# A change to a kernel

A Trainium2 kernel in Tile. Each change is traced through the code before it is run; then its result is given, and at the end why.

## The reference

~~~python
import jax, jax.numpy as jnp
from jax import lax
import numpy as np
D_MODEL = 1024
BATCH = 1
SEQ = 1024
DEPTH = 1
GRID_W = 64
D_MIX = D_MODEL
D_CONV = D_MIX // 2
D_ATTN = D_MIX - D_CONV
HEAD_DIM = 64
N_HEADS = D_ATTN // HEAD_DIM
CONV_WIDTH = 31
NA_ROWS = 8
NA_COLS = 16
D_FF = -(-8 * D_MODEL // (3 * 256)) * 256
D_IN = 2 * D_CONV + 3 * D_ATTN
EPS = 1e-6
kernel_name = "hybrid_conformer_conv_neighbourhood_attn_block"
def rms_norm(x, g):
    xf = x.astype(jnp.float32)
    y = xf * lax.rsqrt(jnp.mean(xf * xf, axis=-1, keepdims=True) + EPS)
    return (y * g.astype(jnp.float32)).astype(x.dtype)
def layer_norm(x, g, b):
    xf = x.astype(jnp.float32)
    mu = jnp.mean(xf, axis=-1, keepdims=True)
    xc = xf - mu
    y = xc * lax.rsqrt(jnp.mean(xc * xc, axis=-1, keepdims=True) + EPS)
    return (y * g.astype(jnp.float32) + b.astype(jnp.float32)).astype(x.dtype)
def conformer_conv(a, gate, dw_kernel, dw_bias, ln_g, ln_b):
    u = a * jax.nn.sigmoid(gate)
    pad = CONV_WIDTH // 2
    y = lax.conv_general_dilated(
        u, dw_kernel[:, None, :], window_strides=(1,), padding=[(pad, pad)],
        dimension_numbers=("NWC", "WIO", "NWC"), feature_group_count=u.shape[-1])
    y = y + dw_bias
    y = layer_norm(y, ln_g, ln_b)
    return jax.nn.silu(y)
def neighbourhood_attention(q, k, v, rpb):
    B, S, H, Dh = q.shape
    rows = S // GRID_W
    kh = min(NA_ROWS, rows)
    kw = NA_COLS
    qg = q.reshape(B, rows, GRID_W, H, Dh)
    kg = k.reshape(B, rows, GRID_W, H, Dh)
    vg = v.reshape(B, rows, GRID_W, H, Dh)
    cols = jnp.arange(GRID_W)
    col_start = jnp.clip(cols - kw // 2, 0, GRID_W - kw)
    col_idx = col_start[:, None] + jnp.arange(kw)[None, :]
    col_bias_idx = col_idx - cols[:, None] + (NA_COLS - 1)
    scale = Dh ** -0.5
    def row_block(r):
        row_start = jnp.clip(r - kh // 2, 0, rows - kh)
        q_r = lax.dynamic_index_in_dim(qg, r, axis=1, keepdims=False)
        k_rows = lax.dynamic_slice_in_dim(kg, row_start, kh, axis=1)
        v_rows = lax.dynamic_slice_in_dim(vg, row_start, kh, axis=1)
        k_win = k_rows[:, :, col_idx]
        v_win = v_rows[:, :, col_idx]
        s = jnp.einsum("bqhd,brqchd->bhqrc", q_r, k_win,
                       preferred_element_type=jnp.float32) * scale
        row_bias_idx = row_start + jnp.arange(kh) - r + (NA_ROWS - 1)
        bias = rpb[:, row_bias_idx][:, :, col_bias_idx]
        s = s + jnp.transpose(bias, (0, 2, 1, 3))[None].astype(jnp.float32)
        p = jax.nn.softmax(s, axis=(-2, -1))
        return jnp.einsum("bhqrc,brqchd->bqhd", p.astype(v_win.dtype), v_win)
    out = lax.map(row_block, jnp.arange(rows))
    return jnp.moveaxis(out, 0, 1).reshape(B, S, H * Dh)
def setup_inputs(seed: int = 0) -> dict:
    key = jax.random.key(seed)
    ks = jax.random.split(key, 16)
    f32 = jnp.float32
    n = lambda k, shape, s: (jax.random.normal(k, shape, f32) * s).astype(f32)
    return {
        "x": n(ks[0], (BATCH, SEQ, D_MODEL), 1.0),
        "norm1_g": 1.0 + n(ks[1], (DEPTH, D_MODEL), 0.02),
        "w_in": n(ks[2], (DEPTH, D_MODEL, D_IN), D_MODEL ** -0.5),
        "q_norm_g": 1.0 + n(ks[3], (DEPTH, HEAD_DIM), 0.02),
        "k_norm_g": 1.0 + n(ks[4], (DEPTH, HEAD_DIM), 0.02),
        "rpb": n(ks[5], (DEPTH, N_HEADS, 2 * NA_ROWS - 1, 2 * NA_COLS - 1), 0.1),
        "dw_kernel": n(ks[6], (DEPTH, CONV_WIDTH, D_CONV), CONV_WIDTH ** -0.5),
        "dw_bias": n(ks[7], (DEPTH, D_CONV), 0.02),
        "conv_ln_g": 1.0 + n(ks[8], (DEPTH, D_CONV), 0.02),
        "conv_ln_b": n(ks[9], (DEPTH, D_CONV), 0.02),
        "w_out": n(ks[10], (DEPTH, D_MIX, D_MODEL), D_MIX ** -0.5),
        "norm2_g": 1.0 + n(ks[11], (DEPTH, D_MODEL), 0.02),
        "w_gate": n(ks[12], (DEPTH, D_MODEL, D_FF), D_MODEL ** -0.5),
        "w_up": n(ks[13], (DEPTH, D_MODEL, D_FF), D_MODEL ** -0.5),
        "w_down": n(ks[14], (DEPTH, D_FF, D_MODEL), D_FF ** -0.5),
    }
def reference(x, norm1_g, w_in, q_norm_g, k_norm_g, rpb, dw_kernel, dw_bias,
              conv_ln_g, conv_ln_b, w_out, norm2_g, w_gate, w_up, w_down):
    B, S, _ = x.shape
    splits = [D_CONV, 2 * D_CONV, 2 * D_CONV + D_ATTN, 2 * D_CONV + 2 * D_ATTN]
    for l in range(DEPTH):
        h = rms_norm(x, norm1_g[l])
        z = h @ w_in[l]
        a, gate, q, k, v = jnp.split(z, splits, axis=-1)
        conv_out = conformer_conv(a, gate, dw_kernel[l], dw_bias[l],
                                  conv_ln_g[l], conv_ln_b[l])
        q = rms_norm(q.reshape(B, S, N_HEADS, HEAD_DIM), q_norm_g[l])
        k = rms_norm(k.reshape(B, S, N_HEADS, HEAD_DIM), k_norm_g[l])
        v = v.reshape(B, S, N_HEADS, HEAD_DIM)
        attn_out = neighbourhood_attention(q, k, v, rpb[l])
        mix = jnp.concatenate([conv_out, attn_out], axis=-1)
        x = x + mix @ w_out[l]
        h = rms_norm(x, norm2_g[l])
        x = x + (jax.nn.silu(h @ w_gate[l]) * (h @ w_up[l])) @ w_down[l]
    return x
_drawn_inputs = setup_inputs
def setup_inputs(seed=0):
    import zlib
    import numpy as np
    out = dict(_drawn_inputs(seed))
    spreads = {}
    factors = {'norm1_g': 5.151,
     'q_norm_g': 8.0,
     'k_norm_g': 8.0,
     'rpb': 5.783,
     'dw_bias': 11.391,
     'conv_ln_g': 19.796,
     'conv_ln_b': 19.197,
     'norm2_g': 4.093}
    for name, (base, spread) in spreads.items():
        noise = np.random.default_rng([zlib.crc32(name.encode()), seed]).standard_normal(out[name].shape)
        drawn = base * np.exp(spread * noise) if base else spread * noise
        out[name] = __import__('jax').numpy.asarray(drawn.astype(out[name].dtype))
    for name, factor in factors.items():
        out[name] = (out[name] * factor).astype(out[name].dtype)
    return out
~~~

## The kernel

This version passes the check below. Parts that the changes do not touch are left out, as marked.

~~~python
import numpy as np
import concourse.bass as bass
import concourse.tile as tile
from concourse import bacc, bass_utils, mybir
F32 = mybir.dt.float32
F32R = mybir.dt.float32r
AF = mybir.ActivationFunctionType
OP = mybir.AluOpType
PSUM = bass.MemoryType.PSUM
P = 128
D = 1024
S = 1024
KB = D // P
# ... lines 14 to 17 left out
FF = 2816
FB = FF // P
EPS = 1e-6
NEG = -1e30
GW = 64
AR = (11, 12)
SIDE = (16, 17, 18, 19, 20, 21, 22)
WIN = ((0, 23), (8, 31), (24, 31), (40, 24))
NCOL = (23, 31, 24)
def layout(v):
    f = {k: np.asarray(a)[0] for k, a in v.items()}
# ... lines 29 to 35 stand in the diff
        f["dw_kernel"].reshape(CW, 4, P).transpose(2, 1, 0).reshape(P, 4 * CW),
        f["dw_bias"].reshape(4, P).T,
        f["conv_ln_g"].reshape(4, P).T,
        f["conv_ln_b"].reshape(4, P).T,
        np.concatenate([f["q_norm_g"]] * 2)[:, None],
        np.concatenate([f["k_norm_g"]] * 2)[:, None],
        f["norm2_g"].reshape(KB, P).T,
    ], axis=1)
    xt = f["x"].T.reshape(4, 2, P, 2, 512).transpose(3, 0, 2, 1, 4)
    out = {
        "x": f["x"],
        "xp": f["x"].reshape(2, 8, 4, 16, D).transpose(4, 0, 2, 3, 1).reshape(KB, P, S),
        "xt": xt,
        "xa": np.concatenate([xt[0, 0, :, 0, :256], f["norm1_g"][:2 * P].reshape(2, P).T], axis=1),
# ... lines 50 to 56 stand in the diff
    }
    return {k: np.ascontiguousarray(a) for k, a in out.items()}
def body(tc, a):
    from contextlib import ExitStack
    with ExitStack() as ctx:
        build(ctx, tc, a)
def build(ctx, tc, a):
# ... lines 64 to 68 left out
    dr = ctx.enter_context(tc.tile_pool(name="dr", bufs=1, space=bass.MemoryType.DRAM))
    def T(tag, shape, bufs, name, dt=F32):
        return sb.tile(shape, dt, tag=tag, bufs=bufs, name=name)
    def G(name, dt=F32):
        return T("G", [P, 1024], 21, name, dt)
    def R(name):
        return T("R", [P, 1024], 4, name)
    def H(name, dt=F32):
        return T("H", [P, 4096], 7, name, dt)
# ... lines 78 to 84 stand in the diff
        return ps.tile([P, 512], F32, tag="tp", bufs=2, name=name)
    def cv(name):
        return ps.tile([P, 1024], F32, tag="cv", bufs=1, name=name)
    def split(hi, lo, src, sub=(pool,)):
        act.copy(hi, src)
        n = src.shape[-1] // len(sub)
        for i, eng in enumerate(sub):
            sl = slice(i * n, (i + 1) * n)
            eng.tensor_tensor(*[w[..., sl] for w in (lo, src, hi.bitcast(F32))], OP.subtract)
    def mac(acc, l, r, start, stop):
        (lh, ll), (rh, rl) = l, r
        pe.matmul(acc, lh, rh, start=start, stop=False, skip_group_check=True)
        pe.matmul(acc, lh, rl, start=False, stop=False, skip_group_check=True)
        pe.matmul(acc, ll, rh, start=False, stop=stop, skip_group_check=True)
    def lr(w):
        return w[:, :512], w[:, 512:]
    woven = []
    def weave():
        if woven:
            woven.pop(0)()
    def unravel():
        while woven:
# ... lines 107 to 109 left out
    def want(src, name, dst, sub=(pool,)):
        chunks.append((src, name, dst, sub))
    def issue():
        if pos[0] < len(chunks):
            src, name, _, _ = chunks[pos[0]]
            if pos[0] not in raws:
                raws[pos[0]] = R(name + "r")
            d = raws[pos[0]]
            if len(src.shape) == 3:
                d = d.rearrange("p (k m) -> p k m", k=src.shape[1])
            sl = slice(512 if name == "wk0" else 0, None)
            nc.sync.dma_start(d[:, sl], src[:, sl])
            pos[0] += 1
    def take(n=1, ahead=True):
        for _ in range(n):
            i = pos[1]
            while pos[0] <= i:
                issue()
            _, _, dst, sub = chunks[i]
            hi, lo = dst()
            split(hi, lo, raws.pop(i), sub)
# ... lines 131 to 133 left out
    def take_parts(jobs, n=4, sub=pool):
# ... lines 135 to 137 left out
        def part(o):
            sl = slice(o, o + w)
            split(hi[:, sl], lo[:, sl], raws[i][:, sl], (sub,))
            if o + w == 1024:
                raws.pop(i)
# ... lines 143 to 145 left out
    def g_pair(name, into):
        def dst():
            hl = (G(name + "h", F32R), G(name + "l", F32R))
# ... lines 149 to 174 left out
    def wo_dst(d, k0):
        def dst():
# ... lines 177 to 181 left out
            else:
                hl = (G(f"wo{d}{k0}h", F32R), G(f"wo{d}{k0}l", F32R))
# ... lines 184 to 194 left out
    def load_x(t):
        x_t[t] = G(f"x{t}")
        nc.sync.dma_start(x_t[t], a["x"][t * P:(t + 1) * P, :])
    def load_xt(h, kp, sl):
        if (h, kp) not in xr:
            xr[h, kp] = G(f"xt{h}{kp}").rearrange("p (k s) -> p k s", s=512)
        ks = slice(1, 2) if (h, kp, sl) == (0, 0, FIRST) else slice(0, 2)
        nc.sync.dma_start(xr[h, kp][:, ks, sl], a["xt"][h, kp][:, ks, sl])
    xr[0, 0] = G("xt00").rearrange("p (k s) -> p k s", s=512)
    raws[0] = R("wk0r")
    ones = ST("ones")[:, :P]
    ident = T("ident", [P, P], 1, "ident")
    par = T("par", [P, 154], 1, "par")
    one = T("one", [P, 1], 1, "one")
# ... lines 209 to 217 left out
    g1 = par[:, 0:8]
    dwk = par[:, 8:132].rearrange("p (c t) -> p c t", t=CW)
    dwb, lng, lnb = par[:, 132:136], par[:, 136:140], par[:, 140:144]
    qg, kg, g2 = par[:, 144:145], par[:, 145:146], par[:, 146:154]
    eps = T("eps", [P, 1], 1, "eps")
# ... lines 223 to 226 left out
    pool.memset(ones, 1.0)
    run_up = tp("up")
    for _ in range(9):
        pe.matmul(run_up[:, :P], ones, ones, start=True, stop=True)
    pool.affine_select(ident, ones, pattern=[[-1, P]], compare_op=OP.is_equal, fill=0.0,
                       base=0, channel_multiplier=1)
    qgs = T("qgs", [P, 1], 1, "qgs")
# ... lines 234 to 239 stand in the diff
        act.activation(sd, ss, AF.Sqrt, bias=eps, scale=scale)
        r = SM(name + "r", n)
        dve.reciprocal(r, sd)
        return r
    r1 = T("r1", [P, 8], 1, "r1")
    def h_split(h, k, sl):
        src, g = xr[h, k // 2][:, k % 2, sl], g1[:, k:k + 1]
        if (h, sl) == (0, FIRST) and k < 2:
            g = xa[:, 256 + k:257 + k]
            if k == 0:
                src = xa[:, :256]
        hi, lo = [w[:, k, sl] for w in hT[h]]
        act.activation(hi, src, AF.Copy, scale=g)
        dve.scalar_tensor_tensor(lo, src, g, hi.bitcast(F32), OP.mult, OP.subtract)
    def bn_sum(t, ss=None):
        st, mv = T("bn", [P, 2, 6], 2, f"sb{t}"), SM(f"sv{t}", 2)
        ss = SM(f"s1{t}", 1) if ss is None else ss
# ... lines 257 to 259 left out
        dve.scalar_tensor_tensor(ss, mv[:, 0:1], mv[:, 0:1], mv[:, 1:2], OP.mult, OP.add)
        return ss, 1.0
    def sq_sum(t, ss=None):
        ss = SM(f"s1{t}", 1) if ss is None else ss
# ... lines 264 to 267 left out
    def root1(t, ss, scale):
        n = ss.shape[-1]
        sd = SM(f"sd1{t}", n)
        act.activation(sd, ss, AF.Sqrt, bias=eps, scale=scale)
        dve.reciprocal(r1[:, t:t + n], sd)
    rb = []
    def r_rows(h):
        if not rb:
            rb.append(G("rb"))
# ... lines 277 to 280 left out
    def nat(n, t, bank=mm):
        z = bank(f"z{n}{t}")
        h, o = divmod(t * P, 512)
        for k in range(KB):
            mac(z, [q[:, k, o:o + P] for q in hT[h]],
                [q[:, (k % 2) * 512:(k % 2) * 512 + 512] for q in wn[n][k // 2]], k == 0, k == KB - 1)
# ... lines 287 to 293 left out
    def channel_sum(c):
        if c == 1:
            cs.append(G("cs"))
        if c > 0:
            pool.tensor_tensor(cs[0], u[0][0] if c == 1 else cs[0], u[c][0], OP.add)
    def sum_split(h):
        if h == 0:
            cr.extend([G("crh", F32R), G("crl", F32R), ST("onesr", F32R)[:, :P]])
            dve.tensor_scalar(cr[2], ident, 0.0, 1.0, op0=OP.mult, op1=OP.add)
        split(*[w[:, h * 512:(h + 1) * 512] for w in cr[:2] + cs])
    def conv_taps():
        for c in range(4):
            while len(u) <= c or not u[c][1]:
# ... lines 307 to 309 left out
            dve.tensor_scalar(acc, uc, dwk[:, c, 15:16], dwb[:, c:c + 1], op0=OP.mult, op1=OP.add)
            yield True
            for t in range(CW):
                if t != 15 and t not in SIDE:
                    o, i = span(t)
                    dve.scalar_tensor_tensor(acc[:, o], uc[:, i], dwk[:, c, t:t + 1], acc[:, o], OP.mult, OP.add)
                    yield True
            for _ in range(2 * len(SIDE)):
                if len(aside) <= c or not aside[c][1]:
                    side()
            dve.tensor_tensor(uc, acc, aside[c][0], OP.add)
# ... lines 321 to 323 left out
    def side_taps():
        for c in range(4):
            while len(u) <= c or not u[c][1]:
                yield
            uc = u[c][0]
            pa = G(f"pa{c}")
            aside.append([pa, False])
            for n, t in enumerate(SIDE):
                o, i = span(t)
                if n == 0:
                    pool.memset(pa[:, S - 1:], 0.0)
                    act.activation(pa[:, o], uc[:, i], AF.Copy, scale=dwk[:, c, t:t + 1])
                else:
                    pr = G(f"pr{c}{t}")
                    act.activation(pr[:, o], uc[:, i], AF.Copy, scale=dwk[:, c, t:t + 1])
                    pool.tensor_tensor(pa[:, o], pa[:, o], pr[:, o], OP.add)
# ... lines 340 to 345 left out
    def pump(n):
        for _ in range(n):
# ... lines 348 to 350 left out
    def head_sq(n, t, z):
        sq, ss = ST(f"sq{n}{t}"), SM(f"s{n}{t}")
        r = r1[:, t:t + 1]
        if n == 1 and t < 4:
            act.activation(sq, z, AF.Square, scale=r)
            dve.tensor_reduce(ss, sq.rearrange("p (h d) -> p h d", d=HD), mybir.AxisListType.X, OP.add)
        else:
            for h in range(NH):
                act.activation(sq[:, h * HD:(h + 1) * HD], z[:, h * HD:(h + 1) * HD], AF.Square, scale=r,
                               accum_out=ss[:, h:h + 1])
        sd = SM(f"d{n}{t}")
        act.activation(sd, ss, AF.Sqrt, bias=eps, scale=1.0 / HD)
        return sd
    def head_scale(n, t, z, sd):
# ... lines 365 to 367 left out
        dve.scalar_tensor_tensor(zn.rearrange("p (h d) -> p h d", d=HD), z.rearrange("p (h d) -> p h d", d=HD),
                                 r1[:, t:t + 1], r[:, :, None].to_broadcast([P, NH, HD]), OP.mult, OP.mult)
        return zn
    def head_T(n, t, zn):
# ... lines 372 to 374 left out
        if n == 0:
            q5 = qT.rearrange("p c (h b j i) -> p c h b j i", h=2, b=4, j=16)
            p5 = pt.rearrange("p (c i b j) -> p c i b j", c=4, i=2, j=16)
            for i in range(2):
                act.activation(q5[:, :, t // 4, :, :, 2 * (t % 4) + i], p5[:, :, i], AF.Copy, scale=qgs)
        else:
            act.activation(kT[:, :, t * P:(t + 1) * P], pt.rearrange("p (c s) -> p c s", s=P), AF.Copy, scale=kg)
    vd = dr.tile([S, 512], F32, name="vd")
    def value_out(t, z):
# ... lines 384 to 396 stand in the diff
            pump(n_taps)
        side()
    def head_post(n, t, z, lag=7):
        def f(n_taps):
            sd = head_sq(n, t, z)
            pump(2 + {(1, 5): 3, (0, 1): 2}.get((n, t), 0))
            zn = head_scale(n, t, z, sd)
# ... lines 404 to 407 left out
    def glu_step(c, h, part, accs, extra=None):
        acc = accs[part] = mm(f"gl{c}{h}{part}")
        w = [q.rearrange("p (k m) -> p k m", m=P) for q in wag[1 - part, c][0]]
        for k in range(KB):
            mac(acc, [q[:, k, :] for q in w], [q[:, k, :] for q in hT[h]], k == 0, k == KB - 1)
# ... lines 413 to 415 left out
        def gate(n_taps):
            sg = accs["sg"] = ST(f"sg{c}{h}")
            row = rb[0][:, h * 512:(h + 1) * 512]
            dve.tensor_tensor(sg, acc, row, OP.mult)
            act.activation(sg, sg, AF.Sigmoid)
            pump(2 if (c, h) == (1, 0) else 1)
            dve.tensor_tensor(sg, sg, row, OP.mult)
            pump(n_taps - 2)
        def val(n_taps):
            if h == 0:
                u.append([G(f"u{c}"), False])
            dve.tensor_tensor(u[c][0][:, h * 512:(h + 1) * 512], acc, accs["sg"], OP.mult)
# ... lines 428 to 431 left out
    zd = dr.tile([4, 2, 512], F32, name="zd")
    def bias_tables():
        neg = G("neg")
# ... lines 435 to 465 left out
    def behind(n=6):
        for _ in range(n):
            if aside_dma:
                aside_dma.pop(0)()
# ... lines 470 to 473 left out
    def four(kp, js, ts):
        for j, t in ((j, t) for j in js for t in ts):
            k = 2 * kp + j
            mac(zs[t], [q[:, k, t * P:(t + 1) * P] for q in hT[0]],
                [q[:, j * 512:(j + 1) * 512] for q in wn[1][kp]], k == 0, k == KB - 1)
# ... lines 479 to 506 left out
    dve.tensor_scalar(qgs, qg, HD ** -0.5, None, op0=OP.mult)
# ... lines 508 to 510 left out
    sq_sum(2, ss[:, 0:1])
    stats1(1)
    root1(2, ss, sq_sum(3, ss[:, 1:2])[1])
    for t in range(4):
        four(3, (0, 1), (t,))
        if t < 3:
            head_post(1, t, zs[t], 2)(4)
    for q in range(4):
# ... lines 519 to 524 stand in the diff
    for at_, k in zip((3, 4, 6, 7), range(4)):
        woven[at_] = lambda k=k: h_split(1, k, ALL)
    accs = {}
    glu_step(0, 0, 0, accs)
    for k in range(4, KB):
        h_split(1, k, ALL)
    ss = SM("s14", 4)
# ... lines 532 to 538 left out
    glu_step(0, 1, 1, accs, lambda _: r_rows(1))
# ... lines 540 to 556 left out
    def table(rh, ty):
        n = AR[rh] * NCOL[ty]
        src = tf[rh, ty].rearrange("j i h c -> (j i) (h c)")
        if rh == 0 and ty == 0:
            parts = [(G(f"tab{k}")[:, :4 * n], 4 * k) for k in range(2)]
# ... lines 562 to 564 left out
        for w, h0 in parts:
            nc.sync.dma_start(w, src[:, h0 * n:h0 * n + w.shape[-1]])
# ... lines 567 to 569 left out
    def value_rows(w, at_, g, src, n):
        m = n if n % 8 == 0 else 16
        for o in range(0, n, m):
            e = min(n, o + m)
            nc.sync.dma_start(w[at_ + o:at_ + e, g, :], src[o:e])
    def whole(n):
        return -(-n // 32) * 32
    def load_vw(cb, *gs):
        c0, ncol = WIN[cb]
        if (cb, gs[0] // 2) not in vwt:
            vwt[cb, gs[0] // 2] = G(f"vw{cb}{gs[0]}").rearrange("p (g d) -> p g d", d=512)
# ... lines 581 to 589 left out
    def load_first():
        c0, ncol = WIN[0]
        w = vwt["first"] = G("vwf").rearrange("p (g d) -> p g d", d=512)
# ... lines 593 to 603 left out
    at = []
# ... lines 605 to 610 left out
    def score_mm(i):
# ... lines 612 to 617 left out
        for hh in range(2):
            s = (mm(f"s{i}{hh}") if s2 is None else lr(s2)[hh])[:, :width(s_)]
# ... lines 620 to 623 left out
    def score_max(i, hh, s):
        s_, hp = divmod(i, 4)
        rh, cb = order[s_]
        if i not in es:
            et[i] = G(f"e{i}").rearrange("p (h n) -> p h n", h=2)
# ... lines 629 to 635 left out
        dve.tensor_tensor_reduce(out=es[i][:, hh], in0=s[hh], in1=tab[rh, cb][2 * hp + hh], scale=-1.0,
                                 scalar=3.0e38, op0=OP.add, op1=OP.min, accum_out=mx[i, hh])
    def score_exp(i, hh):
        e = es[i][:, hh]
        act.activation(e, e, AF.Exp, bias=mx.pop((i, hh)), scale=-1.0, accum_out=sums[i][:, hh:hh + 1])
# ... lines 641 to 644 left out
    def score_norm(i):
        rs = sums.pop(i)
        dve.reciprocal(rs, rs)
        for hh in range(2):
            pool.tensor_scalar(es[i][:, hh], es[i][:, hh], rs[:, hh:hh + 1], 1.0, op0=OP.mult, op1=OP.mult)
    def flip(i):
        if i % 2 == 0:
            cvs[i] = cv(f"p{i}")
        pp[i] = lr(cvs[i]) if i % 2 == 0 else [mm(f"p{i}{hh}") for hh in range(2)]
# ... lines 654 to 734 left out
    cm, xT, acc = [], {}, {}
# ... lines 736 to 754 left out
    def conv_dev(h):
# ... lines 756 to 764 left out
        dve.tensor_tensor(sq[0], sq[0], sq[2], OP.add)
        cw["s", h] = sq[0]
    def conv_var(h):
        if h == 0:
            cw["r", 0], pt = lr(cv("vr0"))
# ... lines 770 to 774 left out
        act.activation(sd, pt[:, :4], AF.Sqrt, bias=eps, scale=1.0 / 512)
# ... lines 776 to 781 left out
    def conv_norm(h, c):
        dve.tensor_tensor(of(c, h), of(c, h), cw["r", h], OP.mult)
    def conv_silu(h, c):
        w = of(c, h)
        act.activation(w, w, AF.Silu, bias=lnb[:, c:c + 1], scale=lng[:, c:c + 1])
        hi, lo = [q[:, c].rearrange("p (b j i) -> p b j i", b=4, j=16) for q in cm[h]]
        split(hi, lo, w.rearrange("p (i b j) -> p b j i", b=4, j=16), (dve,))
    def load_xT(m):
        xT[m] = G(f"xT{m}")
        nc.sync.dma_start(xT[m], a["xp"][m])
    def resid(m, h):
        w = xT[m][:, h * 512:(h + 1) * 512]
        dve.tensor_tensor(w, acc[m, h], w, OP.add)
# ... lines 795 to 801 left out
    for i in range(4, 32, 2):
# ... lines 803 to 833 left out
        if jobs:
            jobs.pop(0)()
# ... lines 836 to 858 left out
    slots = {0: lambda: (weigh(31), evac_hi(7), evac_lo(7)), 2: lambda: (conv_mean(1), conv_dev(1)),
             6: lambda: conv_var(0), 9: lambda: (conv_rows(0), [conv_norm(0, c) for c in range(4)]),
             11: lambda: conv_var(1), 15: lambda: (conv_rows(1), act.activation(warm, eps, AF.Silu)),
             16: lambda: (conv_silu(0, 0), conv_norm(1, 0))}
    woven.extend(slots.get(n, lambda: None) for n in range(17))
# ... lines 864 to 868 left out
    while pos[0] < min(len(chunks), pos[1] + 4):
        issue()
    for m in range(2, 4):
        acc[m, 0] = mm(f"pj{m}0")
        proj(m, 0, ATTN)
    cc = cv("pj01")
    acc[0, 1], acc[1, 1] = cc[:, :512], cc[:, 512:]
# ... lines 876 to 892 left out
        resid(m, 0)
    resid(3, 0)
    ssum, rn, rows = {}, {}, {}
    def square(m, h, eng=pool):
        sq = ST(f"sq2{m}{h}")
        act.activation(sq, xT[m][:, h * 512:(h + 1) * 512], AF.Square)
        if h not in ssum:
# ... lines 900 to 905 stand in the diff
            pe.matmul(pt[:, t:t + 1], ssum[h][:, t * P:(t + 1) * P], one, start=True, stop=True)
        sd, rn[h] = SM(f"r2{h}d", 4), SM(f"r2{h}r", 4)
        act.activation(sd, pt[:, :4], AF.Sqrt, bias=eps, scale=1.0 / D)
        dve.reciprocal(rn[h], sd)
    def token_rows(h):
        rows[h] = tp(f"rw{h}")
        for t in range(4):
# ... lines 913 to 946 stand in the diff
             "m2": {-1: ("P1", "P6"), 0: ("P2", "P5", "P7"), 2: ("P3", "P4")}}
    FIRST_I = {"m1": 4, "m2": 6}
    parted = lambda i, p: i >= FIRST_I.get(p, FB)
    products += [(i, p) for i in range(2, FB) for p in ORDER if not parted(i, p) and (i > 3 or p not in ("m1", "m2"))]
    starts = {i: products.index((i, "m6")) for i in range(2, FB, 2)}
    parts_at = {}
    for i, n0 in starts.items():
        for m, at_ in PARTS.items():
            for o, g in at_.items() if parted(i, m) else ():
                parts_at.setdefault(n0 + o, []).append((m, i, g))
    LEAD = {"load": 2, "P1": -2, "P6": -2, "P7": -2, "P4": -1}
    EARLY = [(i, p) for i0, ps_ in ((0, ("m1", "m2", "m7", "m4", "m6", "m5")), (2, ("m1", "m2")), (0, ("m3",))) for p in ps_
             for i in (i0, i0 + 1)]
    tasks = [(EARLY.index(ip) if ip in EARLY else n, ip) for n, ip in enumerate(products)]
    for n, gs in parts_at.items():
# ... lines 962 to 974 stand in the diff
        if p == "P1":
            quad[j, 0] = lr(G(f"qa{i}{m}", F32R))
            split(*quad[j, 0], w[:, :512], (pool,))
        elif p == "P6":
            sum4[j] = G(f"qs{i}{m}")
            s1, s2, s3, s4 = [sum4[j][:, o:o + 256] for o in range(0, 1024, 256)]
            for o, l, r, op in ((s1, w21, w22, OP.add), (s2, s1, w11, OP.subtract),
                                (s3, w11, w21, OP.subtract), (s4, w12, s2, OP.subtract)):
                dve.tensor_tensor(o, l, r, op)
            quad[j, 1] = lr(G(f"qb{i}{m}", F32R))
            split(*quad[j, 1], sum4[j][:, :512], (pool,))
        elif p == "P7":
            quad[j, 2] = lr(G(f"qc{i}{m}", F32R))
            split(*quad[j, 2], sum4[j][:, 512:], (pool,))
        else:
            t = ST(f"qd{i}{m}", F32R)
            quad[j, 3] = t[:, :256], t[:, 256:]
            split(*quad[j, 3], w22, (pool,))
    tok_raw, tok4, tmp4, pair_sl = {}, {}, {}, [None]
    TOK_AT = {1: (0, 0), 2: (1, 1), 3: (0, 1), 4: (1, 0)}
    def quarter_of(m, q):
        k, c = divmod(q, 2)
        k = 2 * k + HK * (m == "m2")
        return [w[:, k:k + 2, c * 256:c * 256 + 256] for w in h2]
    def tok_sum(m, n):
        g, c = TOK_AT[n]
        if (m, g) not in tok_raw:
            tok_raw[m, g] = G(f"qt{m}{g}").rearrange("p (c k s) -> p c k s", c=2, s=256)
        for k in range(2):
            x11, x12, x21, x22 = [xT[2 * q + k + HK * (m == "m2")][:, e:e + 256] for q in range(2) for e in (0, 256)]
            s1, s2 = [tok_raw[m, TOK_AT[w][0]][:, TOK_AT[w][1], k] if (m, TOK_AT[w][0]) in tok_raw else None for w in (1, 2)]
            l, r = {1: (x12, x11), 3: (x22, x12), 2: (x22, s1), 4: (x21, s2)}[n]
            dve.tensor_tensor(tok_raw[m, g][:, c, k], l, r, OP.subtract)
    def tok_split(m, n):
# ... lines 1009 to 1011 left out
        else:
            t = G(f"qT{n}{m}", F32R).rearrange("p (w k s) -> p w k s", w=2, s=256)
            tok4[m, n] = [t[:, 0], t[:, 1]]
        split(*tok4[m, n], tok_raw[m, g][:, c], (pool,))
    TOK = {17: [(tok_split, "m1", 2)], 18: [(tok_split, "m1", 1)], 19: [(tok_split, "m1", 3)], 21: [(tok_split, "m1", 4)],
           31: [(tok_split, "m2", 3)], 33: [(tok_split, "m2", 1)], 34: [(tok_split, "m2", 2)], 37: [(tok_split, "m2", 4)]}
    def part(m, i, p):
# ... lines 1019 to 1022 left out
        w = {"P1": 0, "P2": 0, "P6": 1, "P5": 1, "P3": 1}.get(p, 2)
        if p in ("P1", "P6", "P7"):
            banks[w] = (tp if w == 2 else mm)(f"q{i}{w}{m}")
        acc = banks[w][:, :256]
        q, h = {"P1": (0, 0), "P2": (0, 1), "P5": (1, 0), "P6": (1, 1), "P7": (2, 0), "P3": (2, 1), "P4": (3, 0)}[p]
        l = [w[:, h * 256:h * 256 + 256] for w in quad[j, q]]
        n = {"P5": 1, "P6": 2, "P7": 3, "P4": 4}.get(p)
# ... lines 1030 to 1034 left out
        if p == "P2":
            if m == "m1":
                gt[i], gt[i + 1] = G(f"g{i}"), G(f"g{i + 1}")
            else:
                sl[i], sl[i + 1] = lr(cv(f"sl{i}"))
        to = gt if m == "m1" else sl
# ... lines 1041 to 1043 left out
        r = gt[i + 1][:, 768:] if m == "m2" else o
        if p in ("P1", "P2"):
            act.copy(o, acc)
        else:
            dve.tensor_tensor(r if p == "P5" else o, acc, {"P4": u, "P7": r}.get(p, c1), OP.add)
        if m == "m2" and p in ("P3", "P4"):
            b = i + (p == "P4")
            dve.tensor_tensor(sl[b], sl[b], gt[b][:, :512], OP.add)
            act.activation(sl[b], sl[b], AF.Silu)
    def prep(n=1, upto=None):
        while tasks and (n > 0 if upto is None else tasks[0][0] <= upto):
            n -= 1
            job = tasks.pop(0)[1]
            if len(job) == 3:
# ... lines 1058 to 1078 stand in the diff
        return xT[k % HK + HK * (r[1] == "2")][:, 512 * (r[0] == "2"):512 * (r[0] == "2") + 512]
    def left(n, k, what):
        sub = pool if (n, k) in ON_POOL else dve
# ... lines 1082 to 1091 stand in the diff
            split(hi, lo, block(o, k), (sub,))
        if "cast" in what:
            act.copy(hi, block(o, k))
        if what == "sub":
            sub.tensor_tensor(lo, block(o, k), hi.bitcast(F32), OP.subtract)
    def lefts(n, first=None, upto=HK):
        for k in range(HK + 1):
            if k < HK:
                first(k) if first else left(n, k, "sum")
            if 0 < k <= upto:
                left(n, k - 1, "split")
# ... lines 1103 to 1116 stand in the diff
        part_ = CONV if (m, h) in acc else ATTN + CONV
        for n in range(KB):
            woven.append(lambda fs=beside.get((m, n), ()) if h else (): [f() for f in fs])
        if (m, h) not in acc:
# ... lines 1121 to 1126 stand in the diff
            resid(q, h)
            square(q, h, pool if m < 7 else dve)
        if h == 1 and m in (1, 2, 3, 4, 5, 6):
            prep(2)
    sop["A11"], sop["A12"] = ([[w[:, o + k] for k in range(HK)] for w in h2] for o in (0, HK))
    sd = dr.tile([QF, P, 7 * 512], F32, name="sd")
    LEFT = {"m1": "A11", "m2": "A12", "m3": "S4", "m4": "A22", "m5": "S1", "m6": "S2", "m7": "S3"}
    gt, bank, sl, u2, late = {}, {}, {}, {}, []
    def product(i, p):
        w = {"m1": "A", "m2": "A", "m7": "D", "m4": "D"}.get(p, "B")
        alone = p == "m2" and parted(i, "m1")
        first = p in ("m1", "m6", "m7") or alone
        if alone:
            if i % 2 == 0:
                pair_sl[0] = lr(cv(f"A{i}"))
            bank[i, w] = pair_sl[0][i % 2]
        elif first:
            bank[i, w] = (tp if w == "D" and i > 1 else mm)(f"{w}{i}")
        acc, (th, tl), s = bank[i, w], top.pop((i, p)), sop[LEFT[p]]
        for k in range(HK):
            mac(acc, [q[:, k * P:(k + 1) * P] for q in (th, tl)], [s[h][k] for h in range(2)],
                k == 0 and first, k == HK - 1)
            weave()
# ... lines 1150 to 1156 stand in the diff
    def evac(i, p, acc):
        if p == "m1":
            gt[i] = G(f"g{i}")
        l, r = lr(gt[i])
        if p == "m1":
# ... lines 1162 to 1168 stand in the diff
            sl[i] = ST(f"sl{i}") if i < 4 else acc
            if parted(i, "m1"):
# ... lines 1171 to 1181 stand in the diff
            gate2(i, acc)
            late.append(lambda: up2(i, r, acc))
    kept = {}
    def keep(i, j, w):
        k, h = divmod(i, 2)
        kept[h, j] = w
        if (j, h) != (1, 0):
            c = {(0, 0): 4, (0, 1): 5, (1, 1): 6}[j, h]
            nc.sync.dma_start(sd[k][:, c * 512:(c + 1) * 512], w)
        seen.add((i, j))
        if all((2 * k + hh, jj) in seen for hh in range(2) for jj in range(2)):
            g11, g21, g12, g22 = kept[0, 0], kept[0, 1], kept[1, 0], kept[1, 1]
            q = [G(f"sd{k}{n}") for n in range(2)]
            (s1, s2), (s3, s4) = lr(q[0]), lr(q[1])
            def f(n):
                o, x, y, op = ((s1, g21, g22, OP.add), (s2, s1, g11, OP.subtract),
                               (s3, g11, g21, OP.subtract), (s4, g12, s2, OP.subtract))[n]
# ... lines 1199 to 1203 left out
    SEQ = ("m1", "m2", "m6", "m5", "m7", "m3", "m4")
    COL = {"m1": 4, "m2": 5, "m6": 1, "m5": 0, "m7": 2, "m3": 3, "m4": 6}
    items = [(p, k) for p in SEQ for k in range(QF)]
    wd, sraw, blk, t2, ops, om = {}, {}, {}, {}, {}, {}
    def load_wd(k, h):
        if k not in wd:
            if k < 18:
                wd[k] = G(f"wd{k}")
# ... lines 1212 to 1216 left out
    def load_item(n):
# ... lines 1218 to 1220 left out
        if n % 2 == 0:
            sraw[n // 2] = R(f"sr{n}")
        w = lr(sraw[n // 2])[n % 2]
        nc.sync.dma_start(w, sd[k][:, COL[p] * 512:(COL[p] + 1) * 512])
        if p == "m1":
            load_wd(k, 0)
        if p == "m2":
            load_wd(k + QF, 0)
            load_wd(k, 1)
        if p == "m6":
            load_wd(k + QF, 1)
    def t2_at(k):
        if 0 not in t2:
            t2[0] = H("t2")
        return (t2[0] if k < 8 else om["m1"])[:, k % 8 * 512:k % 8 * 512 + 512]
    def prep_item(n):
# ... lines 1237 to 1243 left out
        w1, w2 = wd[k], wd.get(k + QF)
        if p == "m2":
            dve.tensor_tensor(w1[:, :512], w1[:, 512:], w1[:, :512], OP.subtract)
        if p == "m6":
            dve.tensor_tensor(t2_at(k), w2[:, 512:], w1[:, :512], OP.subtract)
        if p == "m7":
            dve.tensor_tensor(w1[:, 512:], w2[:, 512:], w1[:, 512:], OP.subtract)
        if p == "m4":
            dve.tensor_tensor(w2[:, :512], w2[:, :512], t2_at(k), OP.subtract)
        src = {"m1": lambda: w1[:, :512], "m2": lambda: w2[:, :512], "m3": lambda: w2[:, 512:],
               "m4": lambda: w2[:, :512], "m5": lambda: w1[:, :512], "m7": lambda: w1[:, 512:],
               "m6": lambda: t2_at(k)}[p]()
        split(q[:, 0], q[:, 1], lr(sraw[n // 2])[n % 2], (dve,))
        split(q[:, 2], q[:, 3], src, (dve,))
        ops[n] = q
    n_prep = [0]
    def prep_items(n):
        for _ in range(n):
            prep_item(n_prep[0])
            n_prep[0] += 1
    after = {1: lambda: (act.activation(warm, eps, AF.Silu), [norm2(k, 1) for k in range(HK)], lefts("S3", upto=2)),
             3: lambda: [left("S3", k, "split") for k in (2, 3)],
             4: lambda: lefts("A22", first=lambda k: norm2(k + HK, 1)),
             5: lambda: lefts("S2"),
             6: lambda: [left("S1", k, "sum cast") for k in range(HK)],
             7: lambda: left("S1", 0, "sub"),
             8: lambda: [left("S1", k, "sub") for k in (1, 2)],
             9: lambda: (left("S1", 3, "sub"), prep(), [tok_sum("m1", w) for w in (1, 2)]),
             10: lambda: (prep(), [left("S4", k, "sum cast") for k in range(HK)]),
             11: lambda: [left("S4", k, "sub") for k in (0, 1)],
             12: lambda: ([left("S4", k, "sub") for k in (2, 3)], prep(), tok_sum("m1", 3)),
             15: lambda: tok_sum("m1", 4),
             18: lambda: [tok_sum("m2", w) for w in (1, 3)],
             19: lambda: [tok_sum("m2", w) for w in (2, 4)]}
    prep(4)
    for n, (i, p) in enumerate(products):
# ... lines 1280 to 1285 left out
        if late and p != "m4":
            late.pop(0)()
        due = extra and p in ("m2", "m5", "m7", "m6", "m3")[:5 if parted(i, "m2") else 4]
        if due and not parted(i, "m1"):
            extra.pop(0)()
        for m, i0, g in parts_at.get(n, ()):
            for q in g:
                part(m, i0, q)
        if n > 11:
# ... lines 1295 to 1300 stand in the diff
            for q in range(4):
                load_item(q)
        if i == FB - 1 and p in ("m5", "m4", "m3"):
            prep_items(1 + (p == "m5"))
    while late:
        late.pop(0)()
    while extra:
        extra.pop(0)()
    GA = [mm(f"A{t}d") for t in range(4)]
    GB = [tp("B0d"), tp("B1d"), *lr(cv("B2d"))]
    res = {}
    def load_res(p, t):
        tok, d = {"m2": (0, 0), "m3": (0, 1), "m4": (1, 0), "m7": (1, 1)}[p]
        res[p, t] = ST(f"res{p}{t}")
        nc.sync.dma_start(res[p, t], xd[4 * d + t][:, tok * 512:(tok + 1) * 512])
    def store(p, t, w, queue=None, o=0):
        tok, d = {"m2": (0, 0), "m3": (0, 1), "m4": (1, 0), "m7": (1, 1)}[p]
        o += tok * 512
        (queue or (nc.scalar if p == "m4" else nc.sync)).dma_start(a["out"][4 * d + t][:, o:o + w.shape[-1]], w)
    def quarter(w, o, t):
        return w[:, o + t * 512:o + t * 512 + 512]
    def finish(p, t):
        acc = (GA if p in ("m1", "m2", "m7", "m4") else GB)[t]
        if p == "m1":
            if t == 0:
                om["m1"] = H("om1")
            (dve.tensor_copy, act.copy)[t % 2](quarter(om["m1"], 2048, t), acc)
        elif p == "m2":
            dve.tensor_tensor(res[p, t], acc, res[p, t], OP.add)
            store(p, t, res[p, t])
        elif p == "m6":
            if t == 0:
                om["u"] = H("ou")
            dve.tensor_tensor(quarter(om["u"], 0, t), acc, quarter(om["m1"], 2048, t), OP.add)
        elif p == "m5":
            dve.tensor_tensor(quarter(om["u"], 2048, t), acc, quarter(om["m1"], 2048, t), OP.add)
        else:
            w = {"m7": quarter(om["u"], 2048, t), "m3": quarter(om["m1"], 2048, t), "m4": quarter(om["u"], 0, t)}[p]
            dve.tensor_tensor(w, acc, w, OP.add)
            if (p, t) != (SEQ[-1], 3):
                store(p, t, w)
    def add_res(p, t):
        w = {"m7": quarter(om["u"], 2048, t), "m3": quarter(om["m1"], 2048, t), "m4": quarter(om["u"], 0, t)}[p]
        pool.tensor_tensor(w, w, res[p, t], OP.add)
    def down(n, t):
        p, k = items[n]
        acc, q = (GA if p in ("m1", "m2", "m7", "m4") else GB)[t], ops[n]
        mac(acc, [q[:, 2 + h, t * P:(t + 1) * P] for h in range(2)], [q[:, h] for h in range(2)],
            k == 0 and p in ("m1", "m6", "m7"), k == QF - 1)
    for s, p in enumerate(SEQ):
        for k in range(QF - 2):
            n = s * QF + k
# ... lines 1353 to 1355 left out
            if p == "m2" and k < 4:
                load_res(p, k)
            for q, at_, k0 in (("m7", "m7", 0), ("m4", "m7", 4), ("m3", "m3", 0)):
# ... lines 1359 to 1362 left out
        for ts in ((0,), (1,), (2,)) if p == SEQ[-1] else ((0,), (1,), (2, 3)):
            for t in ts:
                for k in (QF - 2, QF - 1):
                    down(s * QF + k, t)
            for t in ts:
                finish(p, t)
            if 1 in ts or 3 in ts:
                prep_items(1)
            if p == "m7" and 0 in ts:
                add_res("m4", 3)
            if p == SEQ[-1] and 1 in ts:
                finish(p, 3)
    for half in range(2):
        acc, part_ = GB[half][:, :256], slice(half * 256, half * 256 + 256)
        for k in (QF - 2, QF - 1):
            q = ops[(len(SEQ) - 1) * QF + k]
            mac(acc, [q[:, 2 + h, 3 * P:] for h in range(2)], [q[:, h, part_] for h in range(2)], k == QF - 2, k == QF - 1)
        w = quarter(om["u"], 0, 3)[:, part_]
        dve.tensor_tensor(w, acc, w, OP.add)
# ... lines 1382 to 1388 stand in the diff
        aps[k] = nc.dram_tensor(f"in_{k}", v.shape, mybir.dt.from_np(v.dtype), kind="ExternalInput").ap()
    aps["out"] = nc.dram_tensor("out_0_dram", (KB, P, S), F32, kind="ExternalOutput").ap()
    with tile.TileContext(nc) as tc:
        body(tc, aps)
    r = bass_utils.run_bass_kernel_spmd(nc, [ins], core_ids=[0])
    out = r.results[0]["out_0_dram"].reshape(D, 2, 4, 16, 8)
    return np.ascontiguousarray(out.transpose(1, 4, 2, 3, 0)).reshape(1, S, D)
~~~

## The check

Each version is built for the chip and then run in the instruction-level simulator with its race detector on. The run must end, and the outputs must be finite and agree with the reference within bounds. A version can fail by a data race, a semaphore race, a deadlock, NaN or inf, wrong values, a read of memory that it has not written, or a refusal by the build. The simulator fills memory that was never written with NaN and refuses most reads of bytes that still belong to an earlier tile. Tile gives a tile its slot at its first write; tiles of one tag take their slots in the order in which the code first writes them, while other ready work may be reordered; a deadlock over slots is found when the kernel is built.

## Change 1, to the kernel above

~~~diff
--- before.py
+++ after.py
@@ -29,7 +29,8 @@
     w_in = f["w_in"]
     ag = w_in[:, :2 * DC].reshape(KB, P, 8, P).transpose(2, 1, 0, 3)
     qkv = w_in[:, 2 * DC:].reshape(4, 2, P, 3, 512).transpose(3, 0, 2, 1, 4)
-    gu = np.stack([f["w_gate"], f["w_up"]]).reshape(2, KB, P, FB, P).transpose(3, 0, 2, 1, 4)
+    gu = np.stack([f["w_gate"], f["w_up"]]).reshape(2, 2, KB // 2, P, FB, P).transpose(4, 1, 0, 3, 2, 5)
+    gu = gu.reshape(FB, 4, P, 512)[:, [0, 1, 3, 2]]
     wd = f["w_down"].reshape(FB, P, D)
     par = np.concatenate([
         f["norm1_g"].reshape(KB, P).T,
@@ -50,7 +51,7 @@
         "ag": ag.reshape(8, P, KB * P),
         "qkv": qkv.reshape(3, 4, P, 1024),
         "wo": f["w_out"],
-        "gu": gu.reshape(FB, 2, P, KB * P),
+        "gu": gu.reshape(FB, P, 2048),
         "wd": wd,
         "rpb": f["rpb"],
         "par": par,
@@ -78,7 +79,7 @@
     def ST(name, dt=F32):
         return T("st", [P, 512], 5, name, dt)
     def SM(name, n=8):
-        return T("sm", [P, 8], 12, name)[:, :n]
+        return T("sm", [P, 8], 11, name)[:, :n]
     def mm(name):
         return ps.tile([P, 512], F32, tag="mm", bufs=4, name=name)
     def tp(name):
@@ -234,6 +235,25 @@
     t1 = [dr.tile([NH, 16, 15, ncol], F32, name=f"t1{ty}") for ty, ncol in enumerate(NCOL)]
     tf = {(rh, ty): dr.tile([16, 8, NH, AR[rh] * NCOL[ty]], F32, name=f"tf{rh}{ty}")
           for rh in range(2) for ty in range(3)}
+    QF = FB // 2
+    ms = [m + h * QF for m in range(QF) for h in range(2)]
+    QUAD = {"b11": 0, "b12": 1, "b22": 2, "b21": 3, "T1": 0, "T3": 1, "T2": 2, "T4": 3}
+    td = [dr.tile([P, 2048], F32, name=f"td{i}") for i in range(FB)]
+    def quadrant(i, q):
+        w = td[i] if q[0] == "T" else a["gu"][ms[i]]
+        return w[QUAD[q] * 32:QUAD[q] * 32 + 32]
+    def copy_in(i):
+        if i < FB:
+            nc.sync.dma_start(td[i], a["gu"][ms[i]])
+    adds = [(i, *q) for i0 in range(0, FB, 2) for q in (("T1", "b12"), ("T3", "b22"), ("T2", "T1"), ("T4", "T2"))
+            for i in (i0, i0 + 1)]
+    def add_in(n=1):
+        for _ in range(n):
+            if adds:
+                i, o, w = adds.pop(0)
+                if o == "T4":
+                    copy_in(i + 4)
+                nc.gpsimd.dma_start(quadrant(i, o), quadrant(i, w), accum_op=OP.add)
     def rstd_of(ss, scale, name):
         n = ss.shape[-1]
         sd = SM(name + "d", n)
@@ -384,13 +404,17 @@
         vs = ST(f"vs{t}")
         act.activation(vs, z, AF.Copy, scale=r1[:, t:t + 1])
         nc.scalar.dma_start(vd[t * P:(t + 1) * P, :], vs)
-    pend = []
+    pend, n_step = [], [0]
+    ADD_AT = (3, 9, 21)
     def step(post=None, n_taps=4):
         todo = pend[:]
         pend.clear()
         if post is not None:
             pend.append(post)
         behind()
+        n_step[0] += 1
+        if ADD_AT[0] <= n_step[0] and not (ADD_AT[1] <= n_step[0] < ADD_AT[2] and n_step[0] % 2):
+            add_in()
         for f in todo:
             f(n_taps)
         if not todo:
@@ -519,6 +543,8 @@
         load_xt(1, q, ALL)
     for t in range(4, 8):
         load_x(t)
+    for i in range(4):
+        copy_in(i)
     take(1)
     r_rows(0)
     head_post(1, 3, zs[3], 2)(4)
@@ -900,6 +926,8 @@
             ssum[h] = sq
         else:
             eng.tensor_tensor(ssum[h], ssum[h], sq, OP.add)
+    ng2 = g1[:, :4]
+    dve.tensor_scalar(ng2, g2[:, 4:], -1.0, None, op0=OP.mult)
     def token_sums(h):
         pt = tp(f"ss{h}")
         for t in range(4):
@@ -913,34 +941,28 @@
             pe.transpose(rows[h][:, t * P:(t + 1) * P], rn[h][:, t:t + 1].to_broadcast([P, P]), ident)
     def norm2(k, h):
         w = xT[k][:, h * 512:(h + 1) * 512]
-        dve.scalar_tensor_tensor(w, w, g2[:, k:k + 1], rows[h], OP.mult, OP.mult)
-    HK, QF = KB // 2, FB // 2
-    raw_gu, top, tsum = {}, {}, {}
-    def load_gu(i, j):
-        if i < FB:
-            raw_gu[i, j] = R(f"gu{i}{j}")
-            nc.sync.dma_start(raw_gu[i, j], a["gu"][ms[i], j])
+        g = ng2[:, k - 4:k - 3] if h and k > 3 else g2[:, k:k + 1]
+        dve.scalar_tensor_tensor(w, w, g, rows[h], OP.mult, OP.mult)
+    HK = KB // 2
+    top, raw_gu, n_split, n_load = {}, {}, [0], [0]
+    FACTOR = {"m1": "b11", "m2": "b21", "m3": "b22", "m4": "T4", "m5": "T1", "m6": "T2", "m7": "T3"}
+    def load_gu():
+        if n_load[0] < len(halves):
+            w = R(f"gu{n_load[0]}")
+            for h in range(2):
+                i, p = ip = halves[n_load[0]]
+                raw_gu[ip] = lr(w)[h]
+                nc.sync.dma_start(raw_gu[ip], quadrant(i, FACTOR[p]).rearrange("r (a m) -> (r a) m", a=4))
+                n_load[0] += 1
     tqs = {}
     def tq_slot(name, q, dt=F32):
         if name not in tqs:
             tqs[name] = H(name, dt)
         return tqs[name][:, q * 1024:(q + 1) * 1024]
-    ON_POOL = {("S3", 2), ("S3", 3), ("A22", 1), ("S4", 3), (3, 2), (3, 4),
+    ON_POOL = {("S3", 2), ("S3", 3), ("A22", 1), ("S4", 3),
                (0, "m4"), (0, "m5"), (1, "m4"), (1, "m6")}
     ON_DVE = {(3, "m3"), (3, "m7")}
-    def t_sums(i, ns):
-        (b11, b21), (b12, b22) = lr(raw_gu[i, 0]), lr(raw_gu[i, 1])
-        for n in ns:
-            if n in (1, 3):
-                if i > 1:
-                    tsum[i, n // 2] = G(f"ts{i}{n}")
-                else:
-                    tsum[i, n // 2] = tq_slot("tqa", 2 * i + n // 2)
-            o = lr(tsum[i, (n - 1) // 2])[(n - 1) % 2]
-            l, r = ((b12, b11), (b22, lr(tsum[i, 0])[0]), (b22, b12), (b21, lr(tsum[i, 0])[1]))[n - 1]
-            (pool if (i, n) in ON_POOL else dve).tensor_tensor(o, l, r, OP.subtract)
     ORDER = ("m1", "m6", "m7", "m2", "m5", "m4", "m3")
-    ms = [m + h * QF for m in range(QF) for h in range(2)]
     products = [(i, p) for i0 in (0, 2) for p in ("m1", "m2") for i in (i0, i0 + 1)]
     products += [(i, p) for p in ("m7", "m4", "m6", "m5", "m3") for i in range(2)]
     PARTS = {"m1": {-7: ("P1", "P6"), -5: ("P2", "P5", "P7"), -3: ("P3", "P4")},
@@ -962,13 +984,15 @@
         for m, i, g in gs:
             tasks += [(n - LEAD[q] - 0.5, (m, i, q)) for q in (("load",) if "P1" in g else ()) + g if q in LEAD]
     tasks.sort(key=lambda w: w[0])
+    halves = [job for _, job in tasks if len(job) == 2]
     quad, raw4, sum4 = {}, {}, {}
     def prep_part(m, i, p):
-        j, o = (m, i), 512 * (m == "m2")
+        j = (m, i)
         if p == "load":
             raw4[j] = G(f"qr{i}{m}")
             for b in range(2):
-                nc.sync.dma_start(raw4[j][:, b * 512:(b + 1) * 512], a["gu"][ms[i + b], 0][:, o:o + 512])
+                src = quadrant(i + b, "b11" if m == "m1" else "b21").rearrange("r (a m) -> (r a) m", a=4)
+                nc.sync.dma_start(raw4[j][:, b * 512:(b + 1) * 512], src)
             return
         w = raw4[j]
         w11, w12, w21, w22 = [w[:, o:o + 256] for o in range(0, 1024, 256)]
@@ -1058,21 +1082,15 @@
                 prep_part(*job)
                 continue
             i, p = job
-            if i > 1 and p in ("m6", "m7"):
-                t_sums(i, (1, 2) if p == "m6" else (3, 4))
-            b = {"m1": (0, 0), "m2": (0, 1), "m3": (1, 1)}.get(p)
-            m = {"m5": 0, "m6": 1, "m7": 2, "m4": 3}.get(p)
-            src = lr(raw_gu[i, b[0]])[b[1]] if b else lr(tsum[i, m // 2])[m % 2]
             if i < 4 and p in ("m1", "m2"):
                 top[i, p] = lr(tq_slot(("tqb", "tqc")[i // 2], i % 2 + 2 * (p == "m2"), F32R))
             else:
                 top[i, p] = lr(G(f"t{i}{p}", F32R))
             on_dve = (i < 2 and (i, p) not in ON_POOL) or (i, p) in ON_DVE
-            split(*top[i, p], src, (dve,) if on_dve else (pool,))
-            if p == ("m7" if i in (2, 3) or parted(i, "m2") else "m2"):
-                load_gu(i + 2, 0)
-            if p == "m3":
-                load_gu(i + 2, 1)
+            split(*top[i, p], raw_gu.pop((i, p)), (dve,) if on_dve else (pool,))
+            n_split[0] += 1
+            if n_split[0] % 2 == 0:
+                load_gu()
     sop = {}
     h2 = [H(f"h2{w}", F32R).rearrange("p (k s) -> p k s", s=512) for w in range(2)]
     def block(r, k):
@@ -1082,10 +1100,12 @@
         if n not in sop:
             q = H(n, F32R).rearrange("p (w k s) -> p w k s", w=2, s=512)
             sop[n] = [[q[:, h, i] for i in range(HK)] for h in range(2)]
-        o, l, r, op = {"S3": ("21", "11", "21", OP.subtract), "A22": ("22", "22", "22", None),
-                       "S2": ("22", "22", "21", OP.subtract), "S1": ("21", "22", "11", OP.add),
+        o, l, r, op = {"S3": ("21", "21", "11", OP.subtract), "A22": ("22", "22", "22", None),
+                       "S2": ("22", "22", "21", OP.subtract), "S1": ("21", "11", "22", OP.subtract),
                        "S4": ("22", "12", "22", OP.subtract)}[n]
-        if op is not None and "sum" in what:
+        if n == "S2":
+            dve.scalar_tensor_tensor(block(o, k), block(l, k), -1.0, block(r, k), OP.mult, OP.subtract)
+        elif op is not None and "sum" in what:
             dve.tensor_tensor(block(o, k), block(l, k), block(r, k), op)
         hi, lo = sop[n][0][k], sop[n][1][k]
         if "split" in what:
@@ -1103,14 +1123,13 @@
     def h2_one(k):
         norm2(k, 0)
         split(h2[0][:, k], h2[1][:, k], xT[k][:, :512])
-    for i, j in ((0, 0), (0, 1), (1, 0), (1, 1)):
-        load_gu(i, j)
+    for _ in range(4):
+        load_gu()
     units = [(m, 0) for m in range(4, KB)] + [(m, 1) for m in range(KB)]
     for m in range(4):
         square(m, 0)
     beside = {(1, 1): [lambda: token_sums(0)], (1, 3): [lambda: token_rows(0)],
-              (0, 1): [lambda: t_sums(0, (1, 2))], (0, 3): [lambda: t_sums(0, (3, 4))],
-              (2, 1): [lambda: t_sums(1, (1, 2))], (3, 1): [lambda: t_sums(1, (3, 4))]}
+              }
     for kb, at_ in enumerate(((2, 0), (2, 3), (2, 6), (3, 1), (3, 4), (3, 7), (4, 3), (4, 7))):
         beside.setdefault(at_, []).append(lambda kb=kb: h2_one(kb))
     for m, h in units:
@@ -1121,6 +1140,7 @@
             acc[m, h] = mm(f"pj{m}{h}")
         proj(m, h, part_)
         unravel()
+        add_in()
         if (m, h) == (0, 1):
             continue
         for q in (0, 1) if (m, h) == (1, 1) else (m,):
@@ -1150,7 +1170,7 @@
         return acc
     def gate2(i, acc):
         dve.tensor_tensor(acc, acc, u2[i], OP.add)
-        act.activation(acc, acc, AF.Silu)
+        act.activation(acc, acc, AF.Silu, scale=-1.0)
     def up2(i, r, acc):
         dve.tensor_tensor(r, acc, r, OP.mult)
         keep(i, 1, r)
@@ -1162,7 +1182,7 @@
             act.copy(l, acc)
         elif p == "m6":
             u2[i] = ST(f"u2{i}")
-            dve.tensor_tensor(u2[i], acc, l, OP.add)
+            dve.tensor_tensor(u2[i], acc, l, OP.subtract)
             if i < 2:
                 gate2(i, bank[i, "D"])
         elif p == "m2":
@@ -1171,11 +1191,11 @@
                 dve.tensor_tensor(acc, acc, l, OP.add)
             act.activation(sl[i], acc, AF.Silu)
         elif p in ("m5", "m7"):
-            dve.tensor_tensor(r, acc, l if p == "m7" else r, OP.add)
+            dve.tensor_tensor(r, acc, l if p == "m7" else r, OP.subtract if p == "m7" else OP.add)
             if i < 2 and p == "m5":
                 up2(i, r, bank[i, "D"])
         elif p == "m3":
-            dve.tensor_tensor(l, acc, l, OP.add)
+            dve.tensor_tensor(l, acc, l, OP.subtract)
             dve.tensor_tensor(l, sl[i], l, OP.mult)
             keep(i, 0, l)
         elif i > 1:
@@ -1295,6 +1315,8 @@
             prep(upto=n + (4 if n > 14 else 6))
         if due and parted(i, "m1"):
             extra.pop(0)()
+        if n > 15 and n % 2 == 0:
+            add_in()
         for f, *w in TOK.get(n, ()):
             f(*w)
         if i == FB - 1 and p == "m7":
@@ -1382,7 +1404,7 @@
         store(SEQ[-1], 3, w, (nc.scalar, nc.sync)[half], half * 256)
 def kernel(**inputs):
     arrays = layout(inputs)
-    nc = bacc.Bacc("TRN2", target_bir_lowering=False, num_devices=1, dynamic_dma_scratch_size=64)
+    nc = bacc.Bacc("TRN2", target_bir_lowering=False, num_devices=1, dynamic_dma_scratch_size=128)
     aps, ins = {}, {}
     for k, v in arrays.items():
         ins[f"in_{k}"] = v
~~~

### Trace

1. The hunks in order, without judgement.
- `layout`: `gu` becomes `(FB, P, 2048)`, four 65536-element quadrants per block.
- Tag `sm` goes from 12 to 11 slots.
- New DRAM tiles `td[i]`, helpers `quadrant`, `copy_in`, `add_in`; accumulating DMAs on the gpsimd queue. `ms` and `QF` move up.
- `step` calls `add_in`; four `copy_in` calls follow the loads of x.
- `ng2` overwrites `g1[:, :4]` with the negative of `g2[:, 4:]`; `norm2` uses it for `h` true and `k > 3`.
- `load_gu` loads halves of an R tile from quadrants; `t_sums` goes; `prep_part` loads from `quadrant`.
- `left`: new operands for S3, S1, and a new branch for S2.
- `add_in` in the `units` loop and the product loop; `beside` loses its `t_sums` entries.
- Signs change in `gate2`, m6, m7, m3. DMA scratch goes from 64 to 128.

2. Layout. The reshape axes are (g, khalf, kb, p, fb, m); the transpose gives (fb, khalf, g, p, kb, m). Flattened index khalf*2+g is b11, b12, b21, b22, and `[0, 1, 3, 2]` makes it b11, b12, b22, b21. `QUAD` says 0, 1, 2, 3 for the same names. A quadrant is 32 rows of 2048 = 65536 elements, and `"r (a m) -> (r a) m"` with a=4 gives 128 x 512. That is P rows of four 128-wide K blocks, as `product` indexes with `q[:, k * P:(k + 1) * P]`. The layout is right.

3. The weight sums. `adds` per block: slot 0 += b12 gives T1 = b11+b12; slot 1 += b22 gives T3 = b12+b22; slot 2 += T1 gives T2 = b11+b12+b22; slot 3 += T2 gives T4 = b11+b12+b21+b22. T3 reads b22 from `a["gu"]`, since `quadrant` picks `td` only for names starting with T, so it does not matter that slot 2 changes later. Destination indices are not repeated in one DMA. The Trainium skill warns that an accumulating DMA loses writes landing between its read and its write, so successive ones need a semaphore wait; `td` is a Tile tile, so read/write dependencies on it get their waits.

4. Is `td[i]` copied before its first add? Blocks 0 to 3 come from `for i in range(4): copy_in(i)`. Block i+4 is copied when T4 of block i pops, ahead of the T1 of i+4 in list order. The printed calls before that loop use `head_post(...)(4)` directly and not `step`. Later callers of `step` are partly left out.

5. Are the adds ahead of the loads? The first eight halves include (0,m7), (1,m7), (0,m4), (1,m4), so eight adds must have been issued before `for _ in range(4): load_gu()`. `step` adds from its third call; the count of calls is partly unseen. In the main loop an even n gives 7 adds per 14 products against 8 needed per pair, with the lead from 20 `units` calls. Nothing printed shows a shortfall.

6. Do the signs work if S2 is computed once? Let X = -A22 (`ng2`). S3' = A21-A11; S2' = -X-S3' = A22-A21+A11; S1' = A11-S2' = A21-A22; S4' = A12-S2'. Bank B holds m6, then m6+m5, then m6+m5+m3; bank D holds m7, then m7+m4. The gate is m7+m4+m6-m1. Coefficients: on A11, -(b12+b22)+(b11+b12+b22)-b11 = 0; on A21, (b12+b22)-(b11+b12+b22) = -b11; on A22, -(b11+b12+b22+b21)+(b11+b12+b22) = -b21. So it is -C21, and `scale=-1.0` in the SiLU restores it. r = m7-m1+m6+m5 comes to A21 b12 + A22 b22 = C22. l = m6+m5+m3-m1 comes to A11 b12 + A12 b22 = C12. The algebra is sound, provided each S is what it should be.

7. Is S2 computed once? The old test was `if op is not None and "sum" in what:`. The new lines are `if n == "S2":` with the `scalar_tensor_tensor`, then `elif op is not None and "sum" in what:`. The S2 branch does not test `what`. `after[5]` calls `lefts("S2")`, with `first=None` and `upto=HK` = 4. Run it:
- k=0: `left("S2", 0, "sum")` writes block22[0] = -X-S3' = S2'.
- k=1: `left("S2", 1, "sum")`, then `left("S2", 0, "split")`. The second call enters the same branch again: block22[0] = -S2'-S3' = X+S3'-S3' = X. Then `"split" in what` splits X into `sop["S2"]`.
- k=2 and k=3 repeat this; at k=4 only `left("S2", 3, "split")` runs, with the same effect.
All four blocks end as X = -A22, up to rounding. All lines of `left` from `n not in sop` to the split are printed, and none guards it.

8. Consequences. m6 uses -A22 in place of A22-A21+A11. S1 = `11 - 22` becomes A11+A22, and S4 = `12 - 22` becomes A12+A22. The gate sum on A11 becomes -(b12+b22)-b11, which is not 0, so C21 is wrong; on A22 it is also off. C22 and C12 are wrong likewise: l = -A22(b11+b12+b22) + (A11+A22)(b11+b12) + (A12+A22)b22 - A11 b11 = A11 b12 + A12 b22. So C12 happens to come out right, but the second token half does not: r = (A21-A11)(b12+b22) - A11 b11 - A22(b11+b12+b22) + (A11+A22)(b11+b12) = A21(b12+b22) - A11 b22 - A22 b22, not A21 b12 + A22 b22. Half of the tokens are wrong by order one, and all values stay finite.

9. The rest, briefly. `ng2` overwrites `g1` columns last read by `h_split`, all earlier in the code; `tok_sum` reads only columns below 512, so X does not reach it. `scalar_tensor_tensor` here is VectorE with SBUF operands all at partition 0, which is legal. SBUF: G 86016 + R 16384 + H 114688 + st 10240 = 227328 of 229376 bytes, plus ident 512, par about 640, sm 352, bn 128, r1 and single columns 128, scratch 128: 229216. The net growth is 64 - 32 = 32 bytes; some lines are left out, so an overflow cannot be shown. Whether 11 `sm` slots suffice rests on unseen allocation too.

10. Weighing. The second run of the S2 branch is certain on every schedule and gives finite wrong numbers for the second half of the tokens. Build refusal on space or a slot deadlock is only possible. The forecast is wrong values.

Verdict before the run: it gives wrong values (chance of passing: 3 in 100).

### Result

The version gave wrong values.

~~~text
output 0 (1, 1024, 1024): relative error 2.611e+00 (under 2e-2 is asked for); farthest at (0, 952, 495): -290.7308654785156 for 12.170954704284668
~~~

## Trying a fix

Step 7 found this fault: `if n == "S2":` ignores `what`, so the "split" call rewrites `block(o, k)`. The relative error 2.611e+00 has its farthest value at token 952, in the second half, as step 8 predicts. The repair must limit that write to the "sum" call.

~~~diff
--- before.py
+++ after.py
@@ -1104,5 +1104,5 @@
                        "S2": ("22", "22", "21", OP.subtract), "S1": ("21", "11", "22", OP.subtract),
                        "S4": ("22", "12", "22", OP.subtract)}[n]
-        if n == "S2":
+        if n == "S2" and "sum" in what:
             dve.scalar_tensor_tensor(block(o, k), block(l, k), -1.0, block(r, k), OP.mult, OP.subtract)
         elif op is not None and "sum" in what:
~~~

Each S2 block is now formed once, and a "split" call falls through both branches, so A22-A21+A11 reaches the split, S1 and S4. Step 6 shows that the signs then agree. The build already passed, and the patch adds no tile and only removes instructions. The remaining risk is an `add_in` issued too late for its `load_gu`: that would give finite wrong values which this fault may have hidden, and the number of `step` calls is partly unprinted. Chance of passing: 88 in 100.

The patched version gave wrong values.

~~~text
output 0 (1, 1024, 1024): relative error 4.819e-01 (under 2e-2 is asked for); farthest at (0, 954, 774): 68.24274444580078 for 9.883472442626953
~~~

### A second try, on top of the first

The first fault is gone: 2.611e+00 fell to 4.819e-01, the S2 algebra holds, and another fault that it hid now shows. Wrong values without a race fit a load that precedes its accumulate in program order, so it reads an unsummed quadrant. `products` has 120 entries, and from block 6 a pair takes ten products and needs eight sums, while `if n > 15 and n % 2 == 0` issues five. `load_gu` runs about four R tiles ahead. At (20, "m6"), near n = 97, it needs the 85th add. The loop has issued about 41 and `units` 12, so `step` must supply about 32, some 40 calls. The left-out callers likely give fewer. The change's `add_in` schedule sets this off. A repair must put each add before its load, whatever the counts; `load_gu` is the only reader of T quadrants.

~~~diff
--- before.py
+++ after.py
@@ -952,4 +952,6 @@
             for h in range(2):
                 i, p = ip = halves[n_load[0]]
+                while any(job[:2] == (i, FACTOR[p]) for job in adds):
+                    add_in()
                 raw_gu[ip] = lr(w)[h]
                 nc.sync.dma_start(raw_gu[ip], quadrant(i, FACTOR[p]).rearrange("r (a m) -> (r a) m", a=4))
~~~

The loop pops `adds` in order until the wanted sum has been issued, so each T load follows its add and Tile makes it wait; later `add_in` calls find less or nothing left. No tile is added. `copy_in` and earlier sums still come first in program order, so no cycle of waits arises. Risks are bunched accumulating DMAs against the scratch of 128, and the cause itself, which rests partly on left-out `step` callers. Chance of passing: 77 in 100.

The patched version passed the check.

The run confirms the two hunks together; the patched version was not run on a chip. The `load_gu` hunk was not run without the S2 hunk. The patch cures both faults and gives up only the fixed spread of the adds where it catches up. "`load_gu` is the only reader of T quadrants" is false: `add_in` reads T1 and T2 as sources, in list order. The count of `step` calls, put at likely too few, was a guess at left-out lines.

## Why change 1 failed

Two rules decide the case, both from plain code arithmetic and program order. An in-place update in a phased helper has to run once per block. Before the change the test `if op is not None and "sum" in what:` confined every in-place update of a block in `left` to the "sum" phase. A chip would compute the same wrong numbers (not run).

The second rule is that Tile makes a read wait only for writes that stand before it in program order. A load of a T quadrant issued before its accumulate is ordered ahead of it, so it reads the plain copy from `copy_in`, or `td` before that sum, with no race. Before the change `t_sums` stood in `prep` ahead of the `split` that used its result, or in `beside` for blocks 0 and 1. The change moved the sums to `add_in`, paced by counts of steps and products, and tied no load to its sum. The `while any(...)` loop in `load_gu` restores that tie.

The trace in hindsight. Step 7 decided the first fault and step 8 carried its algebra through, except that "C22 and C12 are wrong likewise" is false for C12, as the same step then finds. The second fault lay in step 5, which has two false counts. The "20 `units` calls" should be 12: four from `range(4, KB)` and eight from `range(KB)`. "7 adds per 14 products" holds for no pair after n = 15: blocks 2 and 3 have 10 products there, blocks 4 and 5 have 12, and from block 6 on m1 and m2 are parted, so a pair has 10 products and gets 5 adds against the 8 it needs. "Nothing printed shows a shortfall" rests on those counts: the eight pairs from block 6 on draw 24 adds from the lead, whose size depends on unseen `step` calls. The runs bear the shortfall out: with S2 mended the values were still wrong, and with the adds tied to their loads the patched version passed. Space and slots, left open in step 9, sufficed, since every version built and ran to its end.

To carry over. When a branch of a helper that is called in phases ("sum", then "split") is rewritten, check that an in-place update is still confined to its own phase, by evaluating every call of the helper for the new branch. When producers are paced by a counter apart from their consumers, recount both rates to the last block, or tie each producer to its consumer in program order.
